# A change to a kernel

A Trainium2 kernel in raw Bass. Each change is traced through the code before it is run; then its result is given, and at the end why.

## The inputs

From the reference program:

~~~python
D_MODEL = 1024
BATCH = 1
SEQ = 256
DEPTH = 2
CHUNK = 64
N_META = 16
D_MIX = D_MODEL
D_POOL = D_MIX // 4
D_CONV = D_MIX // 4
D_RET = D_MIX - D_POOL - D_CONV
POOL_WINDOWS = (2, 4, 8, 16)
N_POOL_GROUPS = len(POOL_WINDOWS)
POOL_GROUP = D_POOL // N_POOL_GROUPS
CONV_WIDTH = 31
RET_HEADS = 4
RET_HEAD_DIM = D_RET // RET_HEADS
ROPE_BASE = 10000.0
D_FF = ((8 * D_MODEL // 3 + 63) // 64) * 64
D_IN = D_POOL + 2 * D_CONV + 4 * D_RET
DEEPNORM_ALPHA = (2.0 * DEPTH) ** 0.25
DEEPNORM_BETA = (8.0 * DEPTH) ** -0.25
LN_EPS = 1e-5
HEAD_DIM = 64
Q_BLOCK = 128
EPS = 1e-6
NEG_INF = -1e30
A_HEADS = 8
A_PATTERNS = ((128, 1), (512, 4), (2048, 16))
B_HEADS = 4
B_DK = 64
B_DV = 128
B_GATE_RANK = 16
B_GATE_TAU = 16.0
B_CHUNK = 64
C_HEADS = 8
C_KV_HEADS = 2
C_WINDOW = 128
D_HEADS = 8
D_Q_RANK = 384
D_KV_RANK = 256
D_NOPE = 64
D_ROPE = 32
D_V = 64
D_FF_2 = -(-8 * D_MODEL // (3 * 256)) * 256
L0_IN = sum(L0_IN_SIZES)
L0_MIX = A_HEADS * HEAD_DIM + B_HEADS * B_DV
def setup_inputs(seed=0):
    out = dict(first_inputs(seed))
    for name, value in second_inputs(seed + 1).items():
        if name != "x":
            out[name + "_2"] = value
    return out
def setup_inputs(seed=0):
    import zlib
    import numpy as np
    out = dict(_drawn_inputs(seed))
    spreads = {}
    factors = {'conv_db': 3.476,
     'conv_ln_b': 6.91,
     'norm_ffn_post_2': 3.329,
     'gla_norm_2': 3.473,
     'mla_q_norm_2': 8.0,
     'mla_kv_norm_2': 7.509}
    for name, (base, spread) in spreads.items():
        noise = np.random.default_rng([zlib.crc32(name.encode()), seed]).standard_normal(out[name].shape)
        drawn = base * np.exp(spread * noise) if base else spread * noise
        out[name] = __import__('jax').numpy.asarray(drawn.astype(out[name].dtype))
    for name, factor in factors.items():
        out[name] = (out[name] * factor).astype(out[name].dtype)
    return out
~~~

## The kernel

This version passes the check below. Parts that the changes do not touch are left out, as marked.

~~~python
from contextlib import ExitStack
import numpy as np
import concourse.bass as bass
from concourse import mybir
F32 = mybir.dt.float32
F32R = mybir.dt.float32r
I32 = mybir.dt.int32
ALU = mybir.AluOpType
ACT = mybir.ActivationFunctionType
AX = mybir.AxisListType
P = 128
D = 1024
KD = D // P
META = 16
SEQ = 256
T = META + SEQ
LAYERS = 2
# ... lines 18 to 20 left out
RMS_EPS = 1e-6
# ... lines 22 to 34 left out
UP_BLOCKS = 2 * KD
# ... lines 36 to 39 left out
SLOT = DOWN_BLOCKS * P
# ... lines 41 to 57 left out
BRANCH_FFN, BRANCH_MIX = 0.5 / ALPHA, 1.0 / ALPHA
U = T + 2
DEFER = 3
LAST_NORM = (LAYERS - 1, 2)
V_LN, V_PSC, V_CDB, V_CG, V_CB, V_GN = 0, 48, 50, 52, 54, 56
# ... lines 63 to 68 left out
    def at(self, sem, ahead):
        return self.n.get(sem.name, 0) + ahead
    def skip(self, sem, by):
        self.n[sem.name] = self.n.get(sem.name, 0) + by
    def next(self, sem, by=1):
        self.skip(sem, by)
        return self.at(sem, 0)
# ... lines 76 to 83 left out
    def slot(self, ahead):
        return (self.c + ahead) % 2
# ... lines 86 to 118 left out
def forward(nc, a):
    with ExitStack() as ctx:
# ... lines 121 to 123 left out
        S = SEQ
# ... lines 125 to 132 left out
        raw = place("raw", [P, 2, SLOT])
# ... lines 134 to 141 left out
        sq = place("sq", [P, KD, T])
# ... lines 143 to 147 left out
        ones = place("ones", [P, P])
# ... lines 149 to 152 left out
        eps = place("eps", [P, 5])
        wgb = place("wgb", [P, 2 * DEFER, 2])
        xstat = place("xstat", [P, 3, 20])
        std = place("std", [P, T])
        rstd = place("rstd", [P, T])
        acc = place("acc", [P, T])
# ... lines 159 to 199 left out
        mu = smalls("mu", [P, T])
        musq = smalls("musq", [P, T])
# ... lines 202 to 219 left out
        dev = table("dev", [P, S])
        var_e = table("var_e", [P, S])
# ... lines 222 to 226 left out
        tok_e = table("tok_e", [P, 2])
# ... lines 228 to 233 left out
        wx_hi = place("wx_hi", [P, UP_BLOCKS * P], F32R, rest_at)
        wx_lo = place("wx_lo", [P, UP_BLOCKS * P], F32R, rest_at + UP_BLOCKS * P * 4)
        both_at = region(*spans)
        both = placer(both_at)
# ... lines 238 to 279 left out
        ps = [ctx.enter_context(nc.psum_tensor(f"bank{i}", [P, 512], F32)) for i in range(8)]
        def sem(name):
            return ctx.enter_context(nc.semaphore(name))
        loaded = [sem(f"raw_loaded{i}") for i in range(2)]
        w_hi_done = sem("w_hi_done")
        w_ready = sem("w_ready")
# ... lines 286 to 308 left out
        u_hi_done = sem("u_hi_done")
        u_ready = sem("u_ready")
        squared = sem("squared")
        acc_added = sem("acc_added")
        acc2_added = sem("acc2_added")
        acc_ready = sem("acc_ready")
        acc2_ready = sem("acc2_ready")
        mean_ready = sem("mean_ready")
        var_ready = sem("var_ready")
        mu_ready = sem("mu_ready")
        musq_ready = sem("musq_ready")
        var_done = sem("var_done")
        std_ready = sem("std_ready")
# ... lines 322 to 367 left out
        dev_in = sem("dev_in")
# ... lines 369 to 421 left out
        vd_copied = sem("vd_copied")
        kd_ready = sem("kd_ready")
# ... lines 424 to 429 stand in the diff
        out_ready = sem("out_ready")
        stored = sem("stored")
# ... lines 432 to 434 left out
        def hs(buf, k, lo=0, n=T):
            return buf[:, k * T + lo:k * T + lo + n]
        def us(buf, k, lo=0, n=T):
# ... lines 438 to 442 left out
        def both_tiles(row, lo=0):
# ... lines 444 to 476 left out
        def _(sp):
            st = Stream()
            sp.dma_start(x_tok[0:META, 0, :], a["meta"]).then_inc(x_loaded[0], 16)
            sp.dma_start(x_tok[META:P, 0, :], a["x"][0:P - META, :]).then_inc(x_loaded[0], 16)
            sp.dma_start(x_tok[:, 1, :], a["x"][P - META:2 * P - META, :]).then_inc(x_loaded[1], 16)
            sp.dma_start(x_tok[0:META, 2, :], a["x"][2 * P - META:SEQ, :]).then_inc(x_loaded[2], 16)
# ... lines 483 to 542 left out
        def _(pool):
# ... lines 544 to 550 left out
            def add_tiles(ready, source, n, tiles=KD - 1):
                for m in range(1, tiles):
                    pool.wait_ge(ready, seen.at(ready, m + 1))
                    if m > 1:
                        pool.wait_ge(acc_added, seen.next(acc_added))
                    pool.tensor_tensor(acc[:, 0:n], acc[:, 0:n] if m > 1 else source[:, 0, 0:n], source[:, m, 0:n],
                                       ALU.add).then_inc(acc_added if m < tiles - 1 else acc_ready, 1)
                seen.skip(ready, KD)
            def residual_sums(taken, last_norm=False):
# ... lines 560 to 562 left out
                for k in range(taken, KD):
                    pool.tensor_tensor(h[:, k, lo:], h[:, k, lo:], m0[:, lo:], ALU.subtract).then_inc(hm_ready, 1)
                for k in range(1, tiles):
# ... lines 566 to 568 left out
                    pool.tensor_tensor(acc[:, lo:], acc[:, lo:] if k > 1 else y[:, 0, lo:], y[:, k, lo:], ALU.add)\
                        .then_inc(acc_added if k < tiles - 1 else acc_ready, 1)
                    pool.wait_ge(squared, seen.at(squared, k + 1))
# ... lines 572 to 597 left out
            pool.wait_ge(var_done, 3 * LAYERS)
# ... lines 599 to 602 left out
            def divide(units):
                for u in units:
                    t, b = UNITS[u % UN][0], u % 2
                    pool.wait_ge(at_inv, u + 1)
                    for e in range(2):
                        last = pool.tensor_scalar(att_p[:, b, e, 1:1 + P * (t + 1)],
                                                  att_p[:, b, e, 1:1 + P * (t + 1)],
# ... lines 610 to 624 stand in the diff
        def _(pe):
            seen, st, first = Seen(), Stream(), First()
            def mm3(out, w, x, first, last):
                pe.matmul(out, w[0], x[0], start=first, stop=False)
                pe.matmul(out, w[0], x[1], start=False, stop=False)
                return pe.matmul(out, w[1], x[0], start=False, stop=last)
            def wpair(slot, b, n=1):
                return w_hi[:, slot, b * P:(b + n) * P], w_lo[:, slot, b * P:(b + n) * P]
            def hpair(k, lo=0, n=T):
                return hs(h_hi, k, lo, n), hs(h_lo, k, lo, n)
            def gpair(k, n):
# ... lines 636 to 645 stand in the diff
                pe.wait_ge(y0_ready, seen.at(y0_ready, 1))
                pe.matmul(ps[6][:, first.lo:T], ones[:], y[:, 0, first.lo:], start=True, stop=True).then_inc(m0_ready, 1)
            def residual_sums():
                pe.wait_ge(acc_ready, seen.next(acc_ready))
                pe.matmul(ps[6][:, first.lo:T], ones[:], acc[:, first.lo:], start=True, stop=True).then_inc(mean_ready, 1)
                pe.wait_ge(acc2_ready, seen.next(acc2_ready))
                pe.matmul(ps[7][:, first.lo:T], ones[:], acc2[:, first.lo:], start=True, stop=True).then_inc(var_ready, 1)
                seen.skip(squared, KD)
            def last_residual_sums():
                lo = first.lo
                pe.wait_ge(acc_ready, seen.next(acc_ready))
                pe.matmul(ps[6][:, lo:T], ones[:], acc[:, lo:], start=True, stop=False)
                pe.wait_ge(y_ready, seen.at(y_ready, 0))
                pe.matmul(ps[6][:, lo:T], ones[:], y[:, KD - 1, lo:], start=False, stop=True).then_inc(mean_ready, 1)
                pe.wait_ge(acc2_ready, seen.next(acc2_ready))
                pe.matmul(ps[7][:, lo:T], ones[:], acc2[:, lo:], start=True, stop=False)
                pe.wait_ge(squared, seen.next(squared, KD))
                pe.matmul(ps[7][:, lo:T], ones[:], sqb[:, (KD - 1) % 2, lo:], start=False, stop=True).then_inc(var_ready, 1)
            def upair(k):
                return us(u_hi, k, first.lo, U - first.lo), us(u_lo, k, first.lo, U - first.lo)
            def first_chunk(tiles, banks, n, slot, half=False):
                for k in range(KD):
                    if half and k == KD // 2:
                        pe.wait_ge(w_ready, chunk_is_split(0))
                    pe.wait_ge(h_ready, seen.next(h_ready))
                    lasts = [mm3(bank[:, first.lo:n], wpair(slot, k * tiles + e), hpair(k, first.lo, n - first.lo),
                                 k == 0, k == KD - 1)
# ... lines 673 to 678 stand in the diff
                    if leads:
                        pe.wait_ge(u_ready, seen.next(u_ready))
                    last = mm3(bank[:, first.lo:U], wpair(slot, k * tiles + e), upair(k), k == 0, k == KD - 1)
                return last
            def sums_are_read():
                pe.wait_ge(var_done, seen.next(var_done))
            def second_sum():
# ... lines 686 to 701 stand in the diff
            def down_by_token():
                for c in range(TOK_CHUNKS):
                    pe.wait_ge(w_ready, chunk_is_split(c))
                    if TOK_UNITS * c < FT:
                        pe.wait_ge(g_ready, seen.at(g_ready, min(FT, TOK_UNITS * (c + 1))))
                    for t in range(2):
                        tok = slice(t * P, (t + 1) * P)
                        for i in range(TOK_UNITS):
                            half, k = divmod(c * TOK_UNITS + i, FT)
                            cols = slice(i * TOK_COLS, (i + 1) * TOK_COLS)
                            last = mm3(ps[4 + 2 * half + t][:, 0:TOK_COLS], (g_hi[:, k, tok], g_lo[:, k, tok]),
                                       (w_hi[:, st.wslot(c), cols], w_lo[:, st.wslot(c), cols]), k == 0, k == FT - 1)
                            if k == FT - 1:
                                last.then_inc(half_done, 1)
# ... lines 716 to 722 stand in the diff
                        last.then_inc(tok_mm, 1)
                    elif c == 7:
                        pe.wait_ge(x_ready, 2)
                        pe.wait_ge(eps_col, 1)
                        for b in range(4):
                            t, half = divmod(b, 2)
                            for n in range(4):
                                last = pe.transpose(ps[b][:, n * P:(n + 1) * P],
# ... lines 731 to 737 stand in the diff
                    if c == 3:
                        pe.wait_ge(sum_in, seen.next(sum_in))
# ... lines 740 to 743 left out
                    for e in range(2):
                        for k in range(KD):
                            last = mm3(ps[b + e][:, 0:S], wpair(st.wslot(j), 2 * k + e), hpair(k, 0, S),
# ... lines 747 to 761 left out
            def ffn_down(n):
                def down(i, j):
                    slot = st.wslot(j)
                    pe.wait_ge(w_ready, chunk_is_split(j, i))
# ... lines 766 to 769 left out
                    for k in range(FT):
                        if isinstance(i, int) and (i, j, k) == (0, 0, FT - 2):
                            pe.wait_ge(g_ready, seen.at(g_ready, FT))
                        if n == T and k == FT - 1:
                            hi, lo = wpair(slot, k)
# ... lines 775 to 789 left out
                seen.skip(g_ready, FT)
                if n == T:
# ... lines 792 to 798 stand in the diff
                    if prelude and c == 0:
                        pe.wait_ge(half_ready, 1)
                    else:
                        pe.wait_ge(w_ready, chunk_is_split(j, i))
# ... lines 803 to 831 left out
            def project_first(tiles, n=T, ready=mix_ready):
                if 0 in tiles:
                    pe.wait_ge(w_ready, chunk_is_split(0))
# ... lines 835 to 842 left out
            def project_out(n=T, start=1, half=None):
                for c in range(start, OUT_CHUNKS):
                    for e in range(2):
                        if half is not None and (c, e) == (start, 0):
                            pe.wait_ge(half_ready, half)
                        else:
                            pe.wait_ge(w_ready, chunk_is_split(c))
# ... lines 850 to 855 left out
                        for k in range(KD):
                            last = mm3(ps[out_bank(n, c, e)][:, first.lo:n], wpair(st.wslot(c), e * KD + k), gpair(k, n),
# ... lines 858 to 861 left out
                st.c += OUT_CHUNKS
                if n == T:
# ... lines 864 to 870 stand in the diff
                        k = 4 * half + g
                        last = pe.matmul(bank[TAIL * g:TAIL * (g + 1), 0:2 * P], h[:, k, T - TAIL:],
                                         raw[:, slot, 2 * k * P:(2 * k + 2) * P], start=half == 0, stop=half == 1)
# ... lines 874 to 882 left out
            def in_tiles(sizes, order, by_token, tokens, banks, copied, n, between, shifted=0):
# ... lines 884 to 892 left out
                for c, tiles in enumerate(sizes):
                    pe.wait_ge(w_ready, chunk_is_split(c))
# ... lines 895 to 1384 left out
        def _(act):
            seen, st, first = Seen(), Stream(), First()
            def split_next(blocks, pairs=0, ahead=1, spare=False, part=None, sooner=0):
                if blocks:
                    slot, into = st.slot(ahead), w_hi[:, st.wslot(ahead)]
                    if spare:
                        into = wx_hi
                    act.wait_ge(loaded[slot], st.loads(ahead, pairs))
                    if not spare:
                        act.wait_ge(chunk_used, st.value(ahead, pairs, -sooner))
                    lo = part * blocks // 2 * P if part else 0
                    hi = blocks // 2 * P if part == 0 else blocks * P
                    last = act.activation(into[:, lo:hi], raw[:, slot, lo:hi], ACT.Copy)
                    if part != 0:
                        last.then_inc(w_hi_done, 1)
                    return last
            def vcol(l, col):
                return vec[:, l, col:col + 1]
            def deviation(n):
                act.wait_ge(var_ready, seen.next(var_ready))
                act.activation(std[:, 0:n], ps[7][:, 0:n], ACT.Sqrt, scale=1.0 / D,
                               bias=eps[:, 0:1] if n == T else eps[:, 1:2]).then_inc(std_ready, 1)
            def shifted_tile(l, i, k):
# ... lines 1408 to 1411 left out
                if (l, i) != LAST_NORM:
                    act.activation(us(u_hi, k, lo, T - lo), y[:, k, lo:], ACT.Identity,
                                   scale=vcol(l, V_LN + 16 * i + k))\
                        .then_inc(u_hi_done, 1)
                if k == 0 and (l, i) != LAST_NORM:
# ... lines 1417 to 1419 left out
                    act.activation(ucol(u_hi, T + 1), bias, ACT.Copy).then_inc(gb_done, 1)
                if k >= 2:
                    act.wait_ge(acc2_added, seen.at(acc2_added, max(1, k - 2)))
                act.activation(sqb[:, k % 2, lo:], y[:, k, lo:], ACT.Square).then_inc(squared, 1)
            def residual_deviation():
                seen.skip(acc2_added, KD - 2)
                act.wait_ge(mu_ready, seen.next(mu_ready))
                act.activation(musq[:, first.lo:], mu[:, first.lo:], ACT.Square).then_inc(musq_ready, 1)
                seen.skip(var_ready, 1)
                act.wait_ge(var_done, seen.next(var_done))
                act.activation(std[:, first.lo:], musq[:, first.lo:], ACT.Sqrt, bias=eps[:, 2:3]).then_inc(std_ready, 1)
# ... lines 1431 to 1438 left out
            def normed_tile(l, i, k):
# ... lines 1440 to 1442 left out
                act.activation(hs(h_hi, k, first.lo, T - first.lo), y[:, k, first.lo:], ACT.Identity, scale=gain, bias=bias)
                act.activation(h[:, k, first.lo:], y[:, k, first.lo:], ACT.Identity, scale=gain, bias=bias).then_inc(affine, 1)
            def carried(k, col):
                act.wait_ge(v_ready, seen.next(v_ready))
                act.activation(hs(h_hi, k, 0, S), xk(k), ACT.Copy, scale=uvec[:, col + k:col + k + 1])\
                    .then_inc(u_hi_done, 1)
                act.activation(sq[:, k, 0:S], xk(k), ACT.Square).then_inc(squared, 1)
            def deviation_of_sum():
                act.wait_ge(sum_in, seen.next(sum_in))
# ... lines 1452 to 1459 stand in the diff
                st.flip ^= 1
                for k in range(KD + 1):
                    if k < KD:
                        if k % 2 == 0:
                            act.wait_ge(t_ready, seen.next(t_ready))
                        act.activation(xk(k), y[:, k, META:T], ACT.Copy, scale=vcol(LAYERS - 1, V_LN + 32 + k))\
                            .then_inc(x0_ready, 1)
                    if k:
                        carried(k - 1, col)
                        if k - 1 in (2, 5):
                            split_next(blocks, 0, 2, False, (k - 1) // 3, 1)
# ... lines 1471 to 1488 stand in the diff
                for k in range(KD):
                    carried(k, col)
                    if k in (2, 5):
                        split_next(blocks, 0, 2, False, k // 3, 1)
                split_next(blocks, 0, 3)
                deviation_of_sum()
                seen.skip(var_ready, 1)
            def square_half(half, t):
# ... lines 1497 to 1499 left out
                act.activation(unread[:], ps[4 + 2 * half + t][:, 0:TOK_COLS], ACT.Square,
                               accum_out=tok_sq[:, t, half:half + 1]).then_inc(tok_squared, 1)
            def down_by_token():
                for c in range(TOK_CHUNKS):
                    if c + 2 < TOK_CHUNKS:
                        split_next(4 * TOK_UNITS, 0, c + 2)
                    if c == 5:
                        square_half(0, 0)
# ... lines 1508 to 1514 stand in the diff
                            act.wait_ge(out_t, b + 1)
                            act.activation(x_last[:, t, half * TOK_COLS:(half + 1) * TOK_COLS],
                                           ps[b][:, 0:TOK_COLS], ACT.Copy).then_inc(out_c, 1)
                        act.activation(wgb[:, 0, 0:1], eps[:, 0:1], ACT.Sqrt)
                for t in range(2):
                    square_half(1, t)
                    act.wait_ge(dev_in, seen.next(dev_in))
                    act.activation(tok_r[:, t, 0:1], tok_d[:, t, 1:2], ACT.Sqrt).then_inc(std_ready, 1)
            def square_tile(m):
                act.wait_ge(y_ready, seen.at(y_ready, m + 1))
                f = bass.ds(m, 1)
                act.activation(sq[:, f, 0:S], y[:, f, 0:S], ACT.Square).then_inc(squared, 1)
# ... lines 1527 to 1578 left out
            def ffn_s(after, by_token=False):
# ... lines 1580 to 1598 left out
                if by_token:
                    down_by_token()
                    return
                def down_tile(i, j, last):
                    c = 2 * i + j if isinstance(i, int) else None
                    if last:
                        return
                    if c == KD - 2:
# ... lines 1607 to 1615 stand in the diff
                if e == tiles - 1:
                    act.wait_ge(chunk_used, st.value(ahead, 0, 2))
                else:
                    act.wait_ge(tile_ready, seen.next(tile_ready))
            def in_tiles(sizes, order, by_token, banks, after, copy, before=lambda c: None, shifted=0):
# ... lines 1621 to 1623 left out
                for c, tiles in enumerate(sizes):
# ... lines 1625 to 1642 left out
            def mix_split(k, n):
                act.activation(g_hi[:, k, first.lo:n], y[:, k, first.lo:n], ACT.Copy,
                               scale=BRANCH_MIX if n == T else 1.0)\
                    .then_inc(mix_hi, 1)
            def project_out(n=T, l=None, start=1):
# ... lines 1648 to 1654 stand in the diff
                        split_next(2 * KD if c + 1 < OUT_CHUNKS else UP_BLOCKS, 0, c + 1)
                    if n < T:
                        square_tile(2 * c)
# ... lines 1658 to 1679 left out
            for k in range(KD):
                if k in (0, 2):
                    lo, hi = k * UP_BLOCKS // 4 * P, (k + 2) * UP_BLOCKS // 4 * P
# ... lines 1683 to 1832 left out
            def value_tiles(c, dst, i):
                act.wait_ge(chunk_used, st.value(c, 0, 2))
                for t in range(2):
                    last = act.activation(dst[:, t, i * P:(i + 2) * P],
                                          ps[EVEN_BY_TOKEN[c]][:, t * 2 * P:(t + 1) * 2 * P], ACT.Copy,
                                          scale=tok_s[:, t:t + 1])
# ... lines 1839 to 1892 left out
            def weights(u):
# ... lines 1894 to 1929 left out
            for g, width in enumerate((384, 256)):
                act.wait_ge(c_var, g + 1)
                act.activation(sig[:, g, 0:S], ps[4 + g][:, 0:S], ACT.Sqrt, scale=1.0 / width,
                               bias=eps[:, 1:2]).then_inc(c_std, 1)
            act.wait_ge(tok_mm, 2)
            act.activation(tok_s[:], ps[1][:, 0:2], ACT.Copy, scale=1.0 / P).then_inc(act_seq, 1)
            act.wait_ge(act_seq, seen.next(act_seq))
            for t in range(2):
                last = act.activation(vc[:, t, :], ps[7][:, (2 * t + 1) * P:(2 * t + 2) * P], ACT.Copy,
                                      scale=tok_s[:, t:t + 1])
            last.then_inc(vc_ready, 1)
            for k in range(5):
                act.wait_ge(c_nrm, k + 1)
                act.activation(g_hi[:, k, 0:S], cqkv[:, k, :], ACT.Copy).then_inc(c_hi, 1)
# ... lines 1944 to 1958 left out
            for t in range(2):
# ... lines 1960 to 1963 left out
                act.activation(vd[:, t, :], ps[t][:, :], ACT.Copy).then_inc(vd_copied, 1)
# ... lines 1965 to 1967 left out
            for u in range(4, 16):
                copied(u - 2)
                weights(u)
# ... lines 1971 to 1978 left out
            copied(14)
            copied(15)
# ... lines 1981 to 1986 stand in the diff
            ffn_s(0, True)
        @block.vector
        def _(dve):
            seen, st, first = Seen(), Stream(), First()
            def link(ins):
                ins.then_inc(dve_seq, 1)
                dve.wait_ge(dve_seq, seen.next(dve_seq))
            def split_next(blocks, pairs=0, ahead=1, spare=False, part=None):
                if blocks:
                    slot = st.slot(ahead)
                    b, n = blocks // 2 * P if part else 0, blocks // 2 * P if part == 0 else blocks * P
                    hi, lo = (wx_hi, wx_lo) if spare else (w_hi[:, st.wslot(ahead)], w_lo[:, st.wslot(ahead)])
                    dve.wait_ge(w_hi_done, st.value(ahead, pairs, 1))
                    last = dve.tensor_tensor(lo[:, b:n], raw[:, slot, b:n], hi[:, b:n].bitcast(F32), ALU.subtract)
                    if part != 0:
                        last.then_inc(w_ready, 1)
            def vcol(l, col):
                return vec[:, l, col:col + 1]
            def inverse_std(n):
                dve.wait_ge(std_ready, seen.next(std_ready))
# ... lines 2007 to 2015 left out
            def take_tile(k, bank, taken):
                lo = first.lo
                if k < taken:
                    dve.tensor_tensor(y[:, k, lo:], h[:, k, lo:], bank[:, lo:T], ALU.add).then_inc(y0_ready, 1)
                else:
                    dve.wait_ge(hm_ready, seen.next(hm_ready))
                    dve.tensor_tensor(y[:, k, lo:], h[:, k, lo:], bank[:, lo:T], ALU.add).then_inc(y_ready, 1)
            def shifted_tile(l, i, k):
# ... lines 2024 to 2032 left out
                dve.wait_ge(u_hi_done, seen.next(u_hi_done))
                dve.scalar_tensor_tensor(us(u_lo, k, lo, T - lo), y[:, k, lo:], vcol(l, gain + k),
                                         us(u_hi, k, lo, T - lo).bitcast(F32), ALU.mult, ALU.subtract).then_inc(u_ready, 1)
            def renormalise(take):
                lo = first.lo
                pairs = [y[:, 2 * j:2 * j + 2, lo:] for j in range(KD // 2)]
                def less_mean(j):
                    dve.tensor_tensor(pairs[j], pairs[j], both_tiles(mu, lo), ALU.subtract).then_inc(t1_ready, 1)
# ... lines 2041 to 2043 left out
                dve.wait_ge(mean_ready, seen.next(mean_ready))
                dve.tensor_scalar(mu[:, lo:], ps[6][:, lo:T], 1.0 / D, None, ALU.mult).then_inc(mu_ready, 1)
                split_next(UP_BLOCKS, 0, 1)
                dve.wait_ge(var_ready, seen.next(var_ready))
                dve.wait_ge(musq_ready, seen.next(musq_ready))
                dve.scalar_tensor_tensor(musq[:, lo:], ps[7][:, lo:T], 1.0 / D, musq[:, lo:], ALU.mult, ALU.subtract)\
                    .then_inc(var_done, 1)
                dve.wait_ge(mu_ready, seen.next(mu_ready))
                less_mean(0)
                less_mean(1)
                dve.wait_ge(std_ready, seen.next(std_ready))
                dve.reciprocal(rstd[:, lo:], std[:, lo:]).then_inc(rstd_ready, 1)
# ... lines 2056 to 2071 left out
            def deferred_norm(c, q, w, banks, free):
# ... lines 2073 to 2077 left out
                for e in range(2):
                    last = dve.scalar_tensor_tensor(q[:, e, lo:], mu[:, lo:], wgb[:, w + e, 0:1], banks[e][:, lo:T],
                                                    ALU.mult, ALU.add)
# ... lines 2081 to 2083 left out
                else:
                    link(last)
                dve.tensor_tensor(q[:, :, lo:], q[:, :, lo:], both_tiles(rstd, lo), ALU.mult).then_inc(q_ready, 1)
            def low_tile(k):
                lo = first.lo
                dve.wait_ge(affine, seen.next(affine))
# ... lines 2090 to 2107 stand in the diff
                for k in range(KD):
                    if k < 2:
                        link(dve.tensor_tensor(xk(k), xk(k), std[:, 0:S], ALU.mult))
                    elif k % 2 == 0:
                        two = h[:, k:k + 2, META:T]
                        row = std[:, 0:S].rearrange("p (a n) -> p a n", a=1).broadcast_to([P, 2, S])
                        link(dve.tensor_tensor(two, two, row, ALU.mult))
                    dve.scalar_tensor_tensor(xk(k), y[:, k, 0:S], uvec[:, col + k:col + k + 1], xk(k),
# ... lines 2116 to 2123 stand in the diff
                                         hs(h_hi, k, 0, S).bitcast(F32), ALU.mult, ALU.subtract)\
# ... lines 2125 to 2130 stand in the diff
                dve.scalar_tensor_tensor(dev[:], ps[7][:, 0:S], 1.0 / D, var_e[:], ALU.mult, ALU.add)\
                    .then_inc(sum_in, 1)
                dve.wait_ge(std_ready, seen.next(std_ready))
# ... lines 2134 to 2136 left out
            def passage(col, blocks):
                pairs = [y[:, 2 * j:2 * j + 2, META:T] for j in range(KD // 2)]
                def less_mean(j):
                    dve.tensor_tensor(pairs[j], pairs[j], both_tiles(mu, META), ALU.subtract).then_inc(t_ready, 1)
                st.flip ^= 1
                dve.wait_ge(mean_ready, seen.next(mean_ready))
                dve.tensor_scalar(mu[:, META:T], ps[6][:, META:T], 1.0 / D, None, ALU.mult).then_inc(mu_ready, 1)
                dve.wait_ge(mu_ready, seen.next(mu_ready))
                less_mean(0)
                dve.wait_ge(var_ready, seen.next(var_ready))
                dve.wait_ge(musq_ready, seen.next(musq_ready))
                dve.scalar_tensor_tensor(musq[:, META:T], ps[7][:, META:T], 1.0 / D, musq[:, META:T],
                                         ALU.mult, ALU.subtract).then_inc(var_done, 1)
                less_mean(1)
                dve.wait_ge(std_ready, seen.next(std_ready))
                for k in range(KD):
                    dve.wait_ge(x0_ready, k + 1)
                    dve.scalar_tensor_tensor(xk(k), std[:, 0:S], vcol(LAYERS - 1, V_LN + 40 + k), xk(k),
                                             ALU.mult, ALU.add).then_inc(v_ready, 1)
# ... lines 2156 to 2210 left out
            def ffn(after, n=T, l=None, i=None, deferred=False):
# ... lines 2212 to 2221 left out
                def up(i, j, c):
# ... lines 2223 to 2246 left out
                    hi = g_hi[:, f, lo:n].rearrange("p a n -> p (a n)")
# ... lines 2248 to 2255 left out
                def gated(c):
# ... lines 2257 to 2263 left out
                    dve.scalar_tensor_tensor(g_lo[:, c, lo:], gf[:, j, lo:], BRANCH_FFN, g_hi[:, c, lo:].bitcast(F32),
                                             ALU.mult, ALU.subtract).then_inc(g_ready, 1)
# ... lines 2266 to 2288 left out
            def ffn_s(after, by_token=False):
# ... lines 2290 to 2294 left out
                def product(i, j, c):
# ... lines 2296 to 2300 left out
                    hi = g_hi[:, f, 0:S].rearrange("p a n -> p (a n)")
                    dve.tensor_copy(hi, gf[:, j, 0:S]).then_inc(g_hi_done, 1)
                    dve.wait_ge(g_hi_done, seen.at(g_hi_done, i * 2 + (j + 1)))
                    dve.tensor_tensor(g_lo[:, f, 0:S].rearrange("p a n -> p (a n)"), gf[:, j, 0:S],
                                      hi.bitcast(F32), ALU.subtract).then_inc(g_ready, 1)
                def up(i, j, last):
# ... lines 2307 to 2309 left out
                        return
                    if c == 2:
# ... lines 2312 to 2322 stand in the diff
                    product(i, j, c)
                pairs_of(dve, FT, up, 6)
# ... lines 2325 to 2327 left out
                if by_token:
# ... lines 2329 to 2404 left out
            for k in range(KD):
                if k in (0, 2):
                    lo, hi = k * UP_BLOCKS // 4 * P, (k + 2) * UP_BLOCKS // 4 * P
# ... lines 2408 to 2413 left out
            for l in range(LAYERS):
# ... lines 2415 to 2491 left out
                def split_first_output():
                    slot, half = st.slot(12), KD * P
                    hi, lo = w_hi[:, st.wslot(12)], w_lo[:, st.wslot(12)]
# ... lines 2495 to 2553 left out
                seen.skip(tile_ready, 8)
                st.c += len(IN_GROUPS)
# ... lines 2556 to 2561 stand in the diff
                b, keys = u % 2, P * (t + 1)
                dve.wait_ge(at_s, u + 1)
                if u >= 2:
# ... lines 2565 to 2568 left out
                link(add_bias(unit_banks(u, start), b, t, j, keys))
# ... lines 2570 to 2574 left out
            def sloped(rel):
                def add(banks, b, t, j, keys):
# ... lines 2577 to 2676 left out
            def split_in_halves():
                slot, part = st.slot(2), KD * P
                hi, lo = w_hi[:, st.wslot(2)], w_lo[:, st.wslot(2)]
# ... lines 2680 to 2743 left out
            def low_part(p, t):
                dve.wait_ge(od_hi, 2 * p + t + 1)
                hi = g_hi[:, 4 * p:4 * p + 4, t * P:(t + 1) * P]
# ... lines 2747 to 2837 left out
    seen = chunk[:, None] <= chunk[None, :]
    d = np.where(seen[None], gamma[:, None, None] ** dist[None], 0.0) * P ** -0.5
    dk = np.zeros((P, HEADS, SEEN))
    for i, (lo, m) in enumerate(KTOK):
        n = T - SEEN_FROM[i]
        for at in range(0, P, TAIL if m < P else P):
# ... lines 2844 to 2877 left out
def blocks(w, cols=P):
# ... lines 2879 to 2993 left out
    for at in range(0, P, TAIL):
# ... lines 2995 to 3010 left out
~~~

## The check

Each version is built for the chip and then run in the instruction-level simulator with its race detector on. The run must end, and the outputs must be finite and agree with the reference within bounds. A version can fail by a data race, a semaphore race, a deadlock, NaN or inf, wrong values, a read of memory that it has not written, or a refusal by the build. The simulator fills memory that was never written with NaN and refuses most reads of bytes that still belong to an earlier tile. The race detector takes semaphore waits and drains, with what follows from them, as order. Queue order serves between TensorE's matmuls and transposes, except in the row-tile case below; on another engine it does not order a compute instruction's write after an earlier compute instruction's read, whatever the distance. It also counts as data races, when nothing orders them, two engines on one PSUM bank and 32-partition quadrant, reads included; two matmuls from different row tiles of one tiling mode into one bank and quadrant; and two Pool instructions in which different Q7 cores both read or both write the same 16 partitions, the cores being counted from each operand's start partition. A wait on an engine's compute instruction covers its earlier compute instructions. Most reads of SBUF or PSUM bytes last written under another tensor's name are refused, padding included.

## Change 1, to the kernel above

~~~diff
--- before.py
+++ after.py
@@ -424,6 +424,8 @@
         out_t = sem("out_t")
         out_c = sem("out_c")
         half_done = sem("half_done")
+        spare_hi = sem("spare_hi")
+        spare_ready = sem("spare_ready")
         eps_row = sem("eps_row")
         eps_col = sem("eps_col")
         tok_squared = sem("tok_squared")
@@ -610,15 +612,14 @@
                                                   att_inv[:, b, e:e + 1], None, ALU.mult)
                     last.then_inc(at_norm, 1)
             for layer in range(2):
+                seen.skip(squared, KD)
                 if not layer:
-                    add_tiles(squared, sq, S, KD)
                     divide(range(UN))
                 else:
                     pool.wait_ge(at_done, UN)
                     pool.dma_start(gain_row[:], a["last_gain"]).then_inc(tables_loaded, 16)
-                    add_tiles(squared, sq, S, KD)
-                add_tiles(squared, sq, S)
-                add_tiles(squared, sq, S, KD)
+                add_tiles(squared, sq, S, KD - 2)
+                seen.skip(squared, KD)
                 if not layer:
                     add_tiles(squared, sq, S)
         @block.tensor
@@ -636,10 +637,16 @@
                 return g_hi[:, k, first.lo:n], g_lo[:, k, first.lo:n]
             def chunk_is_split(ahead, pairs=0):
                 return st.value(ahead, pairs, 3)
-            def output_sum(n):
+            def output_sum(n, summed, scaled):
+                if scaled:
+                    pe.wait_ge(eps_row, 1)
+                    pe.matmul(ps[7][:, 0:n], ones[:], var_e[:], start=True, stop=False)
                 pe.wait_ge(acc_ready, seen.next(acc_ready))
-                pe.matmul(ps[7][:, 0:n], ones[:], acc[:, 0:n], start=True, stop=False)
+                pe.matmul(ps[7][:, 0:n], ones[:], acc[:, 0:n], start=not scaled, stop=False)
                 seen.skip(y_ready, KD)
+                for m in range(summed, KD - 1):
+                    pe.wait_ge(squared, seen.at(squared, m + 1))
+                    pe.matmul(ps[7][:, 0:n], ones[:], sq[:, m, 0:n], start=False, stop=False)
                 pe.wait_ge(squared, seen.next(squared, KD))
                 pe.matmul(ps[7][:, 0:n], ones[:], sq[:, KD - 1, 0:n], start=False, stop=True).then_inc(var_ready, 1)
             def shift():
@@ -673,6 +680,8 @@
                              for e, bank in zip(range(tiles), banks)]
                 return lasts
             def shifted_tile(bank, slot, tiles, e, leads):
+                if leads:
+                    seen.skip(u_hi_done, KD)
                 for k in range(KD):
                     if leads and k == KD - 2:
                         residual_sums()
@@ -686,16 +695,28 @@
                 pe.wait_ge(acc_ready, seen.next(acc_ready))
                 pe.matmul(ps[7][:, 0:S], ones[:], acc[:, 0:S], start=True, stop=True).then_inc(var_ready, 1)
                 seen.skip(squared, KD)
-            def first_pair():
-                pe.wait_ge(w_ready, chunk_is_split(1))
+            def first_pair(halved=0):
+                if halved:
+                    pe.wait_ge(w_ready, chunk_is_split(0))
+                    pe.wait_ge(spare_ready, halved)
+                else:
+                    pe.wait_ge(w_ready, chunk_is_split(1))
                 weights = (wpair(st.wslot(0), 0, UP_BLOCKS), (wx_hi, wx_lo))
                 for k in range(KD):
+                    if halved and k == KD // 2:
+                        pe.wait_ge(w_ready, chunk_is_split(1))
+                    x_hi, x_lo = hpair(k, 0, S)
+                    pe.wait_ge(u_hi_done, seen.next(u_hi_done))
+                    for c, (hi, lo) in enumerate(weights):
+                        for e in range(2):
+                            b = (2 * k + e) * P
+                            pe.matmul(ps[2 * c + e][:, 0:S], hi[:, b:b + P], x_hi, start=k == 0, stop=False)
+                            pe.matmul(ps[2 * c + e][:, 0:S], lo[:, b:b + P], x_hi, start=False, stop=False)
                     pe.wait_ge(u_ready, seen.next(u_ready))
                     for c, (hi, lo) in enumerate(weights):
                         for e in range(2):
                             b = (2 * k + e) * P
-                            last = mm3(ps[2 * c + e][:, 0:S], (hi[:, b:b + P], lo[:, b:b + P]), hpair(k, 0, S),
-                                       k == 0, k == KD - 1)
+                            last = pe.matmul(ps[2 * c + e][:, 0:S], hi[:, b:b + P], x_lo, start=False, stop=k == KD - 1)
                         if k == KD - 1:
                             last.then_inc(chunk_used, 1)
                 st.flip ^= 1
@@ -716,7 +737,7 @@
                     if c + 1 < TOK_CHUNKS:
                         last.then_inc(chunk_used, 1)
                     if c == 6:
-                        pe.wait_ge(eps_row, 1)
+                        pe.wait_ge(eps_row, 2)
                         for t in range(2):
                             last = pe.matmul(ps[0][:, t:t + 1], var_e[:, t * P:(t + 1) * P], ones[:, 0:1],
                                              start=True, stop=True)
@@ -731,7 +752,7 @@
                                                     h[:, 4 * half + n, META + t * P:META + (t + 1) * P], ident[:])
                             last.then_inc(out_t, 1)
             def ffn_s(by_token=False):
-                first_pair()
+                first_pair(2 if by_token else 1)
                 def up(i, j, c=None):
                     pe.wait_ge(w_ready, chunk_is_split(j, i))
                     b = 2 * c if c in (2, 3) else 2 * j
@@ -792,7 +813,7 @@
                     seen.skip(y_ready, KD)
                     seen.skip(y0_ready, 1)
                 else:
-                    output_sum(n)
+                    output_sum(n, KD - 1, True)
             def ffn(n=T, shifted=0, prelude=False):
                 def up(i, j, c=None):
                     slot = st.wslot(j)
@@ -864,7 +885,7 @@
                     seen.skip(y_ready, KD)
                     seen.skip(y0_ready, 2)
                 else:
-                    output_sum(n)
+                    output_sum(n, KD - 2, False)
             def last_tokens(bank, slot):
                 for half in range(2):
                     for g in range(4):
@@ -1452,8 +1473,9 @@
                 act.activation(dev_s[:], dev[:], ACT.Sqrt).then_inc(std_ready, 1)
             def passage(col, blocks):
                 seen.skip(acc2_added, KD - 2)
-                act.wait_ge(mu_ready, seen.next(mu_ready))
-                act.activation(musq[:, META:T], mu[:, META:T], ACT.Square).then_inc(musq_ready, 1)
+                act.wait_ge(mean_ready, 3 * LAYERS)
+                act.activation(musq[:, META:T], ps[6][:, META:T], ACT.Square, scale=1.0 / D).then_inc(musq_ready, 1)
+                seen.skip(mu_ready, 1)
                 seen.skip(var_ready, 1)
                 act.wait_ge(var_done, seen.next(var_done))
                 act.activation(std[:, 0:S], musq[:, META:T], ACT.Sqrt, bias=eps[:, 2:3]).then_inc(std_ready, 1)
@@ -1471,18 +1493,21 @@
                 split_next(blocks, 0, 3)
                 deviation_of_sum()
                 seen.skip(var_ready, 1)
-            def last_squares(after, bank):
+            def last_squares(after, bank, halved):
                 split_next(after, 0, 1)
                 square_tile(KD - 2)
-                split_next(after, 0, 2, True)
-                act.activation(wgb[:, 0, 0:1], eps[:, 0:1], ACT.Sqrt)
+                if halved:
+                    split_next(after, 0, 2, True, 0).then_inc(spare_hi, 1)
+                else:
+                    split_next(after, 0, 2, True)
                 act.wait_ge(chunk_used, st.value(0, 0, 2))
                 act.activation(sq[:, KD - 1, 0:S], bank[:, 0:S], ACT.Square).then_inc(squared, 1)
+                if halved:
+                    split_next(after, 0, 2, True, 1)
             def new_residual(col, scaled, blocks):
                 if scaled:
-                    act.wait_ge(dev_in, seen.next(dev_in))
-                    act.activation(std[:, 0:S], dev[:], ACT.Sqrt).then_inc(std_ready, 1)
-                    seen.skip(var_ready, 1)
+                    act.wait_ge(var_ready, seen.next(var_ready))
+                    act.activation(std[:, 0:S], ps[7][:, 0:S], ACT.Sqrt, scale=1.0 / D).then_inc(std_ready, 1)
                 else:
                     deviation(S)
                 st.flip ^= 1
@@ -1508,7 +1533,7 @@
                         square_half(0, 1)
                     elif c == 6:
                         act.wait_ge(tok_mm, 3)
-                        act.activation(tok_e[:], ps[0][:, 0:2], ACT.Copy, scale=1.0 / P).then_inc(eps_col, 1)
+                        act.activation(tok_e[:], ps[0][:, 0:2], ACT.Copy, scale=1.0 / D).then_inc(eps_col, 1)
                     elif c == 8:
                         for b in range(4):
                             t, half = divmod(b, 2)
@@ -1607,9 +1632,10 @@
                         return
                     split_next(DOWN_BLOCKS, i, j + 2)
                     square_tile(i * 2 + j)
+                act.activation(wgb[:, 0, 0:1], eps[:, 0:1], ACT.Sqrt)
                 pairs_of(act, KD, down_tile)
                 st.c += KD - 1
-                last_squares(after, ps[5])
+                last_squares(after, ps[5], False)
                 st.c += 1
                 seen.skip(y_ready, KD)
             def tile_is_ready(ahead, e, tiles):
@@ -1648,7 +1674,7 @@
                 for c in range(OUT_CHUNKS):
                     if n < T and c + 1 == OUT_CHUNKS:
                         st.c += c
-                        last_squares(UP_BLOCKS, ps[5])
+                        last_squares(UP_BLOCKS, ps[5], True)
                         st.c -= c
                         continue
                     if c >= start:
@@ -1981,6 +2007,7 @@
             high_part(1, 0)
             split_next(2 * KD, 0, 4)
             high_part(1, 1)
+            act.activation(wgb[:, 0, 0:1], eps[:, 0:1], ACT.Sqrt)
             st.c += 3
             project_out(S)
             new_residual(U_RMS + 48, False, UP_BLOCKS)
@@ -2090,18 +2117,14 @@
                 dve.tensor_tensor(hs(h_lo, k, lo, T - lo), h[:, k, lo:], hs(h_hi, k, lo, T - lo).bitcast(F32),
                                   ALU.subtract)\
                     .then_inc(h_ready, 1)
-            def deviation_in():
-                dve.wait_ge(var_ready, seen.next(var_ready))
-                dve.scalar_tensor_tensor(dev[:], ps[7][:, 0:S], 1.0 / D, var_e[:], ALU.mult, ALU.add)\
-                    .then_inc(dev_in, 1)
             def new_residual(col, scaled, blocks):
                 if scaled:
                     split_next(blocks, 0, 0)
-                split_next(blocks, 0, 1, True)
-                if scaled:
-                    deviation_in()
+                    split_next(blocks, 0, 1, True)
                 else:
-                    dve.wait_ge(var_ready, seen.next(var_ready))
+                    spare_half()
+                dve.wait_ge(var_ready, seen.next(var_ready))
+                seen.skip(squared, KD)
                 copy_tile(bass.ds(KD - 1, 1), ps[5])
                 dve.wait_ge(std_ready, seen.next(std_ready))
                 st.flip ^= 1
@@ -2116,8 +2139,20 @@
                                              ALU.mult, ALU.add).then_inc(v_ready, 1)
                     if k:
                         low(k - 1, col + 8)
+                    if k == 2 and not scaled:
+                        split_next(blocks, 0, 1, True, 1)
                 low(KD - 1, col + 8)
                 carried_deviation(blocks)
+            def spare_half():
+                n = UP_BLOCKS // 2 * P
+                dve.wait_ge(spare_hi, seen.next(spare_hi))
+                dve.tensor_tensor(wx_lo[:, 0:n], raw[:, st.slot(1), 0:n], wx_hi[:, 0:n].bitcast(F32), ALU.subtract)\
+                    .then_inc(spare_ready, 1)
+            def squares_added():
+                dve.wait_ge(squared, seen.next(squared, KD))
+                for n in (4, 2):
+                    link(dve.tensor_tensor(sq[:, 0:n, 0:S], sq[:, 0:n, 0:S], sq[:, n:2 * n, 0:S], ALU.add))
+                dve.tensor_tensor(acc[:, 0:S], sq[:, 0, 0:S], sq[:, 1, 0:S], ALU.add).then_inc(acc_ready, 1)
             def low(k, col):
                 dve.wait_ge(u_hi_done, seen.next(u_hi_done))
                 dve.scalar_tensor_tensor(hs(h_lo, k, 0, S), xk(k), uvec[:, col + k:col + k + 1],
@@ -2125,6 +2160,7 @@
                     .then_inc(u_ready, 1)
             def carried_deviation(blocks):
                 split_next(blocks, 0, 2)
+                squares_added()
                 split_next(blocks, 0, 3)
                 link(dve.scalar_tensor_tensor(var_e[:], std[:, 0:S], RMS_EPS, std[:, 0:S], ALU.mult, ALU.mult))
                 dve.wait_ge(var_ready, seen.next(var_ready))
@@ -2312,11 +2348,7 @@
                         split_next(UP_BLOCKS, 0, 4)
                         product(0, 0, 0)
                         product(0, 1, 1)
-                        eps_in = dve.tensor_scalar(var_e[:], dev[:], RMS_EPS, None, ALU.mult)
-                        if by_token:
-                            eps_in.then_inc(eps_row, 1)
-                        else:
-                            link(eps_in)
+                        dve.tensor_scalar(var_e[:], dev[:], RMS_EPS * D / P, None, ALU.mult).then_inc(eps_row, 1)
                     gate(i, j, c)
                     if c != 2:
                         split_next(down_blocks if c is not None and c >= FT - 2 else UP_BLOCKS, i, j + 2)
@@ -2556,6 +2588,7 @@
                 project_out(T, l)
                 ffn(UP_BLOCKS, T, l, 2, True)
             first.lo = 0
+            seen.skip(squared, 3 * LAYERS * KD)
             passage(U_RMS, 2 * KD)
             def logits(u, low, add_bias):
                 t, j = UNITS[u % UN]
~~~

### Trace

1. Inventory, in diff order.
- New semaphores `spare_hi` and `spare_ready`.
- Pool: `add_tiles` calls over `sq` and `acc` are reshuffled, with `seen.skip(squared, KD)`.
- PE `output_sum(n, summed, scaled)`: may open bank 7 with `var_e`, and adds tiles `summed..KD-2`.
- PE `shifted_tile`: skips KD on `u_hi_done`.
- PE `first_pair(halved)`: splits each product into hi and lo parts, and waits on `spare_ready` and `u_hi_done`.
- PE by-token path: `eps_row` wait becomes 2. `ffn_s` passes 2 or 1. Two `output_sum` calls get arguments.
- ACT `passage`: waits on `mean_ready` and squares from `ps[6]`; `mu_ready` becomes a skip.
- ACT `last_squares`: halved spare split. `new_residual`: reads `ps[7]` directly. `tok_e` scale is 1/D. The Sqrt warm-ups move.
- DVE: `deviation_in` removed; `spare_half` and `squares_added` added; `var_e` scaled by D/P; a `squared` skip before `passage`.

2. Pool against the order of `squared`. In one half the increments come in groups of eight: passage carried, `project_out`, `new_residual` carried, `ffn_s`, then the scaled `new_residual` for layer 0. The carried groups now belong to DVE. Pool in layer 0: skip 8, `add_tiles(..., KD - 2)` which skips 8 itself, skip 8, `add_tiles(squared, sq, S)`. In layer 1 the first skip takes the scaled residual's group, then the 8 of `project_out`. The counts agree. DVE starts at 3*2*8 = 48, `squares_added` takes +8, and `new_residual` skips 8 for the producer group. These agree too.

3. Is every tile summed once? With `tiles=KD-2=6`, m runs 1..5, so `acc` holds tiles 0..5, and m = 5 raises `acc_ready`. PE with `summed=6` adds m = 6, then tile 7. With the default `tiles=7`, `acc` holds 0..6; `range(7, 7)` is empty and tile 7 follows. `squares_added` folds 8 to 4 to 2 with `link` after each fold, then 1 into `acc`. `second_sum` multiplies `acc` alone. The sums are complete.

4. Scale of epsilon. The ones matmul sums 128 equal rows of `dev * RMS_EPS * D / P`, giving `dev * RMS_EPS * D`, and the Sqrt scale 1/D restores `dev * RMS_EPS`. In the by-token path one matmul column sums 128 partitions and `tok_e` divides by D: the same value. `eps_row` rises once per `ffn_s`, so waits 1 and 2 fit. The value holds.

5. `var_e` reuse: `carried_deviation` overwrites it later on DVE. Before that DVE passed `dve.wait_ge(var_ready, ...)` in `new_residual`, raised by the last matmul of the bank 7 group. PE matmuls complete in order, so the `var_e` read is over.

6. `first_pair(halved)`: the first pair waits for `spare_ready` 1, the second for 2; `spare_half` runs once in each unscaled residual. The second half's `w_ready` comes from DVE after k = 2, `low(1)`, and PE needs it only at k = 4. DVE needs no PE result of tiles 2 or 3 there, so no cycle shows. The hi-part matmuls read `hpair` hi after `u_hi_done`, and the lo parts after `u_ready`. Each bank has `start` only on the first matmul at k = 0 and `stop` on the last. PE's `u_hi_done` base rests partly on which calls have `leads`, whose lines are left out.

7. ACT in `last_squares`: the half 0 split increments `spare_hi` on the returned instruction; `blocks` is UP_BLOCKS, so the return is not None. Half 1 raises `w_hi_done`, which the DVE part 1 split waits for. Consistent.

8. ACT `passage`. Old: `act.wait_ge(mu_ready, ...)`, then a Square read of SBUF `mu`. New: `act.wait_ge(mean_ready, 3 * LAYERS)`, then `act.activation(musq[:, META:T], ps[6][:, META:T], ACT.Square, scale=1.0 / D)`. Is the value 6 right? The PE side raises `mean_ready` once per norm, three norms in two layers, so 6 means the last mean sum is in bank 6. Numerically (sum/D)^2 equals the old value. The data from PE is ordered.

9. Who else touches bank 6 then? DVE `passage`: `dve.wait_ge(mean_ready, seen.next(mean_ready))`, then `dve.tensor_scalar(mu[:, META:T], ps[6][:, META:T], 1.0 / D, None, ALU.mult).then_inc(mu_ready, 1)`. Both engines are released by the same sixth increment and read columns 16..271 of bank 6 on all 128 partitions. Is there an order between the reads? The only edge from DVE's read to ACT was `mu_ready`, now replaced by `seen.skip(mu_ready, 1)`. The edge back, `musq_ready`, is awaited by DVE only after the `tensor_scalar`, its own `mu_ready` wait and `less_mean(0)`. ACT's next DVE-raised wait, `var_done`, comes after its Square. Neither read precedes the other by any printed wait.

10. Do two reads matter? The Trainium skill's PSUM page says two engines on one bank and quadrant collide, ScalarE read with VectorE read included, raising an error and mostly returning wrong data. The check counts reads too. The pair is therefore a bank conflict in all four quadrants.

11. Other PSUM pairs. In `new_residual`, ACT reads `ps[7]` for the Sqrt while DVE's `copy_tile` uses `ps[5]`: different banks. ACT's Square of `ps[5]` precedes `squared`, which PE awaits before `var_ready`, and DVE's copy now waits on `var_ready`: ordered. For bank 7 in `carried_deviation`, DVE reads after a new `var_ready`; ACT's Sqrt came before `std_ready`, so it is ordered.

12. Weighing: no earlier deadlock or illegal operand follows from the printed lines. The counts and sums close, and a ScalarE read of fp32 PSUM is legal. The bank 6 conflict in `passage` is present on every schedule, since no edge separates the two reads. The forecast is that the race detector reports ACT's Square and DVE's `tensor_scalar` on bank 6.

Verdict before the run: it fails with a data race (chance of passing: 4 in 100).

### Result

The version failed with a data race.

~~~text
PsumBankConflict: PSUM bank conflict (core 0): Activation READ(bank6) and the earlier DVE READ(bank6) both use PSUM bank 6, partitions 0-31, and nothing orders them: the earlier instruction is DVE instruction #878 and engine Activation is only synchronized with DVE instructions through #877.
Prior Instruction I-14230 : DVE TensorScalarPtr wait:S[mean_ready]>=6 out=[dt.float32@mu_99_set+16:[[272, 128], [1, 256]]] in=[dt.float32@bank6_set+16:[[512, 128], [1, 256]], 0.0009765625] op0=AluOpType.mult reverse0=False op1=AluOpType.bypass reverse1=False apply_transpose=False is_tensor_scalar_addr=False is_scalar_tensor_tensor=False is_tensor_tensor_scan=False negate_second_output=False  update:S[mu_ready]++1
Current Instruction I-11721 : ACT Activation wait:S[mean_ready]>=6 out=[dt.float32@musq_100_set+16:[[272, 128], [1, 256]]] in=[dt.float32@bank6_set+16:[[512, 128], [1, 256]], 0, 0.0009765625, 0] func=ActivationFunctionType.Square  update:S[musq_ready]++1
~~~

## Trying a fix

Step 9 found it: ACT I-11721 and DVE I-14230 (#878) both read bank 6 at `mean_ready` 6. ACT's order reaches only #877, since `mu_ready` is merely skipped. The repair awaits DVE's `mu_ready` and keeps the new bank read.

~~~diff
--- before.py
+++ after.py
@@ -1474,7 +1474,6 @@
             def passage(col, blocks):
                 seen.skip(acc2_added, KD - 2)
-                act.wait_ge(mean_ready, 3 * LAYERS)
+                act.wait_ge(mu_ready, seen.next(mu_ready))
                 act.activation(musq[:, META:T], ps[6][:, META:T], ACT.Square, scale=1.0 / D).then_inc(musq_ready, 1)
-                seen.skip(mu_ready, 1)
                 seen.skip(var_ready, 1)
                 act.wait_ge(var_done, seen.next(var_done))
~~~

DVE's read raises `mu_ready`, so ACT's Square follows that read and, through it, the sixth `mean_ready`. The count advances once, as the skip did. DVE awaits `mu_ready` and `musq_ready` only afterwards, so no cycle arises. The remaining risk lies beyond `passage`, which the failed run never cleared: the split spare weights, or the early `var_e` matmul into bank 7, whose earlier bank users are partly left out. A pass is likelier than not. Chance of passing: 80 in 100.

The patched version passed the check.

The run confirms that awaiting `mu_ready` removes the conflict, and no second fault showed; the patched version was not run on a chip. The fault is cured, because ACT's bank read now follows DVE's. Given up is ACT's release at `mean_ready`, beside DVE: only the direct bank read remains of the change in `passage`. Making DVE await `musq_ready` before its `tensor_scalar` is another place to order the two; no run tried it.

## Why change 1 failed

The deciding rule is that two engines may not use one PSUM bank and quadrant unordered, reads included; the check and the Trainium skill's PSUM page give it. Before the change ACT squared the SBUF copy `mu`, so it never touched the bank here, and its wait ordered that read after DVE's write.

A chip would be exposed too: on trn2 the page measured ScalarE and VectorE reads of one bank and quadrant raising `PSUM_COLLISION`, with colliding reads mostly returning wrong data. This kernel on a chip is not run.

The trace in hindsight. The verdict before the run was right. Steps 9 and 10 decided it, and both hold: the first found the missing edge, the second supplied the rule for two reads.

The `u_hi_done` base in step 6 rested partly on left-out lines. The patched version differs from the failing one only in ACT's `passage`, so its pass removes that doubt for the simulator. It also bears out there what steps 2, 3, 5, 7 and 11 found for the `squared` counts, the tile sums, the reuse of `var_e`, the halved spare split and the other bank pairs. The epsilon scale rests on the arithmetic of step 4, since a wrong factor on so small a term need not carry the outputs past the bounds. It also keeps the square taken from `ps[6]`, so the arithmetic of step 8 passed the bounds as well. The trace named no second fault, and none showed.

To carry over. When an engine's read moves from an SBUF copy to the PSUM bank behind it, and its wait moves from the copier's semaphore to the producer's, check for an order between it and the copier's own read of that bank, since unordered reads by two engines of one bank and quadrant can collide as well.
